# A change to a kernel

A Trainium2 kernel in Tile for eight cores. Each change is traced through the code before it is run; then its result is given, and at the end why.

## The inputs

From the reference program:

~~~python
D_MODEL = 1024
BATCH = 1
SEQ = 1024
DEPTH = 1
CTX_LEN = 256
GRID_W = 64
FOURIER_GROUPS = 4
FOURIER_GROUP_DIM = 128
FOURIER_WIDTH = FOURIER_GROUPS * FOURIER_GROUP_DIM
MLA_HEADS = 8
QK_NOPE_DIM = 64
QK_ROPE_DIM = 32
V_HEAD_DIM = 64
Q_LORA_RANK = 256
KV_LORA_RANK = 128
MIX_WIDTH = FOURIER_WIDTH + MLA_HEADS * V_HEAD_DIM
KV_COL = FOURIER_WIDTH + Q_LORA_RANK
IN_WIDTH = FOURIER_WIDTH + Q_LORA_RANK + KV_LORA_RANK + QK_ROPE_DIM
D_FF = -(-8 * D_MODEL // (3 * 256)) * 256
ROPE_BASE = 10000.0
NORM_EPS = 1e-6
Q_BLOCK = 128
kernel_name = "hybrid_fnet_mla_dit_block"
_drawn_inputs = setup_float32
def setup_float32(seed: int = 0) -> dict:
    key = jax.random.key(0)
    ks = jax.random.split(key, 20)
    f32 = jnp.float32
    def w(k, shape, fan_in):
        return jax.random.normal(k, shape, f32) * fan_in ** -0.5
    def gain(k, shape):
        return 1.0 + 0.1 * jax.random.normal(k, shape, f32)
    return {
        "x": jax.random.normal(ks[0], (BATCH, SEQ, D_MODEL), f32),
        "c": jax.random.normal(ks[1], (BATCH, D_MODEL), f32),
        "ctx": jax.random.normal(ks[2], (BATCH, CTX_LEN, D_MODEL), f32),
        "c_ctx": jax.random.normal(ks[3], (D_MODEL,), f32),
        "w_ada": w(ks[4], (DEPTH, D_MODEL, 6 * D_MODEL), D_MODEL),
        "b_ada": 0.02 * jax.random.normal(ks[5], (DEPTH, 6 * D_MODEL), f32),
        "g_pre_mix": gain(ks[6], (DEPTH, D_MODEL)),
        "g_post_mix": gain(ks[7], (DEPTH, D_MODEL)),
        "g_pre_ffn": gain(ks[8], (DEPTH, D_MODEL)),
        "g_post_ffn": gain(ks[9], (DEPTH, D_MODEL)),
        "w_in": w(ks[10], (DEPTH, D_MODEL, IN_WIDTH), D_MODEL),
        "g_q_a": gain(ks[11], (DEPTH, Q_LORA_RANK)),
        "w_q_b": w(ks[12], (DEPTH, Q_LORA_RANK, MLA_HEADS * (QK_NOPE_DIM + QK_ROPE_DIM)), Q_LORA_RANK),
        "g_kv_a": gain(ks[13], (DEPTH, KV_LORA_RANK)),
        "w_kv_b": w(ks[14], (DEPTH, KV_LORA_RANK, MLA_HEADS * (QK_NOPE_DIM + V_HEAD_DIM)), KV_LORA_RANK),
        "w_fourier": w(ks[15], (DEPTH, FOURIER_GROUPS, FOURIER_GROUP_DIM, FOURIER_GROUP_DIM), FOURIER_GROUP_DIM),
        "w_out": w(ks[16], (DEPTH, MIX_WIDTH, D_MODEL), MIX_WIDTH),
        "w_gate": w(ks[17], (DEPTH, D_MODEL, D_FF), D_MODEL),
        "w_up": w(ks[18], (DEPTH, D_MODEL, D_FF), D_MODEL),
        "w_down": w(ks[19], (DEPTH, D_FF, D_MODEL), D_FF),
    }
def setup_float32(seed=0):
    import zlib
    import numpy as np
    out = dict(_drawn_inputs(seed))
    spreads = {}
    factors = {'ctx': 4.186, 'g_q_a': 8.0}
    for name, (base, spread) in spreads.items():
        noise = np.random.default_rng([zlib.crc32(name.encode()), seed]).standard_normal(out[name].shape)
        drawn = base * np.exp(spread * noise) if base else spread * noise
        out[name] = __import__('jax').numpy.asarray(drawn.astype(out[name].dtype))
    for name, factor in factors.items():
        out[name] = (out[name] * factor).astype(out[name].dtype)
    return out
def setup_inputs():
    return {k: jnp.asarray(v).astype(jnp.bfloat16) for k, v in setup_float32(0).items()}
~~~

## The kernel

This version passes the check below.

~~~python
import math
from contextlib import ExitStack
import numpy as np
import ml_dtypes
import concourse.bass as bass
from concourse import mybir
from concourse.libnrt import PhysicalAddress, get_dma_mask_from_physical, logical_to_physical_core_id
BF = mybir.dt.bfloat16
F32 = mybir.dt.float32
ACT = mybir.ActivationFunctionType
ALU = mybir.AluOpType
AX = mybir.AxisListType
ALL = ("core_a", "core_b", "hbm")
RG = [list(range(8))]
EPS = 1e-6
T, D, F = 1024, 1024, 2816
KT = 8
NF = F // 256
def input_shard_spec():
    return {
        "x": (None, ALL, None),
        "c": (None, ALL),
        "c_ctx": (ALL,),
        "w_ada": (None, ALL, None),
        "ctx": (None, ALL, None),
        "w_kv_b": (None, None, ALL),
        "w_gate": (None, None, "hbm"),
        "w_up": (None, None, "hbm"),
        "w_down": (None, "hbm", None),
    }
def _tables():
    bf = ml_dtypes.bfloat16
    t = np.arange(T)
    ang = 2 * np.pi * ((t[:, None] * t[None, :]) % T) / T
    cs = np.cos(ang) / math.sqrt(T)
    sn = np.sin(ang) / math.sqrt(T)
    dft = np.zeros((8, 128, 8, 256), np.float32)
    for r in range(8):
        for k in range(8):
            dft[r, :, k, 0:128] = cs[k * 128:(k + 1) * 128, r * 128:(r + 1) * 128]
            dft[r, :, k, 128:256] = sn[k * 128:(k + 1) * 128, r * 128:(r + 1) * 128]
    c = np.arange(128)
    ac = 2 * np.pi * ((c[:, None] * c[None, :]) % 128) / 128
    cdft = np.concatenate([np.cos(ac), -np.sin(ac)], axis=1) / math.sqrt(128)
    half = 8
    inv = 10000.0 ** (-np.arange(half, dtype=np.float64) / half)
    row, col = t // 64, t % 64
    ar, acol = row[:, None] * inv[None], col[:, None] * inv[None]
    cos32 = np.concatenate([np.cos(ar), np.cos(ar), np.cos(acol), np.cos(acol)], 1)
    sin32 = np.concatenate([-np.sin(ar), np.sin(ar), -np.sin(acol), np.sin(acol)], 1)
    rope = np.concatenate([cos32, sin32], 1).reshape(8, 128, 64).astype(np.float32)
    ident = np.eye(128, dtype=np.float32)
    consts = np.concatenate([ident, -ident, cdft], axis=1)
    return (dft.reshape(8, 128, 2048).astype(bf), consts.astype(bf), rope)
def _phys(arm, r):
    return logical_to_physical_core_id(arm.logical - arm.logical % 8 + r, arm.node_id_4, trn_type="TRN2")
def _route(arm, r):
    ph = _phys(arm, r)
    pa = PhysicalAddress.from_phys(ph)
    return dict(pid=pa.pnc, routing_id=pa.rid, dma_engine_mask=get_dma_mask_from_physical(arm.pa.phys, ph))
def _engines(arm, src, dst):
    return bin(get_dma_mask_from_physical(_phys(arm, src), _phys(arm, dst))).count("1")
def kernel(tc, ins, outs):
    nc = tc.nc
    out = outs[0]
    V, S, G, P, SY = nc.vector, nc.scalar, nc.gpsimd, nc.tensor, nc.sync
    ET = mybir.EngineType
    dft_np, const_np, rope_np = _tables()
    dft_d = nc.inline_tensor(dft_np, name="dft_tab")
    const_d = nc.inline_tensor(const_np, name="const_tab")
    rope_d = nc.inline_tensor(rope_np, name="rope_tab")
    stack = ExitStack()
    sp = stack.enter_context(tc.sbuf_pool(name="sb", bufs=1))
    ps = stack.enter_context(tc.psum_pool(name="ps", bufs=1))
    def sb(shape, dt, name, **k):
        return sp.tile(shape, dt, name=name, **k)
    def psB(name, dt=F32):
        return ps.tile([128, 512 if dt == F32 else 1024], dt, name=name, tag="B", bufs=8)
    def flat(ap):
        return ap.rearrange("p a b -> p (a b)")
    cin = sb([128, 2], BF, "cin")
    rowsB = sb([59, 128], BF, "rowsB")
    rowsC = sb([24, 128], BF, "rowsC")
    consts = sb([128, 512], BF, "consts")
    ident, nident, cdft = consts[:, 0:128], consts[:, 128:256], consts[:, 256:512]
    x_sb = sb([128, D], BF, "x_sb")
    ctx_sb = sb([32, D], BF, "ctx_sb")
    a1 = sb([128, 2048], BF, "a1", tag="tmp")
    a2 = sb([128, 4096], BF, "a2", tag="w8a")
    w_qkv = [sb([128, 4, 416], BF, f"w_qkv{i}") for i in range(2)]
    w_u = sb([128, KT, 512], BF, "w_u", tag="w8b")
    wq = sb([128, 2, 768], BF, "wq")
    wkv = sb([128, 128], BF, "wkv")
    rope = sb([128, 64], F32, "rope")
    dft = sb([128, KT, 256], BF, "dft")
    wf = sb([128, 4, 128], BF, "wf")
    wout = [sb([128, 4, D], BF, f"wout{i}") for i in range(2)]
    GCH = [(0, 4), (4, 4), (8, 3)]
    gate = [sb([128, KT, n * 128], BF, f"gate{f}") for f, n in GCH]
    up = [sb([128, KT, n * 128], BF, f"up{f}") for f, n in GCH]
    DCH = [(0, 4), (4, 4), (8, 3)]
    modall = sb([128, 9, 32], F32, "modall")
    kvT = sb([128, 8, 160], BF, "kvT")
    K = sb([128, 1280], BF, "K")
    Q = sb([128, T], BF, "Q")
    U = sb([128, 8, 512], BF, "U")
    m8 = sb([128, 9, 32], F32, "m8")
    attn = sb([128, 8, 64], BF, "attn")
    h2P = sb([128, KT, 128], BF, "h2P")
    yrecv = sb([128, D], BF, "yrecv")
    o_all = sb([128, 7, D], BF, "o_all")
    st = sb([128, 32], F32, "st")
    cols = sb([128, 83], F32, "cols")
    Vt = sb([128, 10, 65], BF, "Vt")
    mhalf = sb([128, 1], F32, "mhalf")
    wz = sb([128, 512], BF, "wz")
    ones = sb([128, 1], BF, "ones")
    V.memset(wz[:], 0.0)
    V.memset(st[:], 1.0)
    mxs = sb([128, 8, 3], F32, "mxs")
    G.memset(mxs[:], -3.0e38)
    G.memset(mhalf[:], -0.5)
    G.memset(ones[:], 1.0)
    G.memset(Vt[:, :, 64:65], 1.0)
    G.memset(K[96:128, :], 0.0)
    G.memset(K[96:97, :], 1.0)
    G.memset(Q[96:128, :], 0.0)
    def act_rstd(slot, ss, parts=128):
        G.tensor_scalar(slot, ss, EPS, None, ALU.add)
        G.tensor_tensor(slot, slot, mhalf[0:parts, :], ALU.pow)
    stack.enter_context(tc.manual_schedule(engines=None))
    w_ada, b_ada = ins["w_ada"], ins["b_ada"]
    wi = ins["w_in"][0].rearrange("(k p) c -> p k c", p=128)
    def rows(eng, dst, r0, n, src):
        eng.dma_start(out=dst[r0:r0 + n, :], in_=src.rearrange("(k p) -> k p", p=128))
    th = sb([128, 2], F32, "th")
    SY.dma_start(out=x_sb[:], in_=ins["x"][0])
    S.dma_start(out=cin[:, 0:1], in_=ins["c"][0].rearrange("(p o) -> p o", o=1))
    SY.dma_start(out=cin[:, 1:2], in_=ins["c_ctx"].rearrange("(p o) -> p o", o=1))
    SY.dma_start(out=a1[:], in_=w_ada[0, :, 0:2048])
    S.activation(th[:], st[:, 30:32], ACT.Exp)
    SY.dma_start(out=consts[:], in_=const_d[:, :])
    SY.dma_start(out=ctx_sb[:], in_=ins["ctx"][0])
    SY.dma_start(out=w_qkv[0][:], in_=wi[:, 0:4, 512:928])
    rows(SY, rowsB, 0, 48, b_ada[0])
    rows(SY, rowsB, 48, 8, ins["g_pre_mix"][0])
    rows(SY, rowsB, 56, 1, ins["g_kv_a"][0])
    rows(SY, rowsB, 57, 2, ins["g_q_a"][0])
    pid = SY.partition_id()
    SY.dma_start(out=rope[:], in_=rope_d[bass.ds(pid, 1), :, :].rearrange("o p c -> p (o c)"))
    cc_stack = ExitStack()
    cc = cc_stack.enter_context(tc.collective(
        replica_groups=RG,
        shared_outs=[modall[:, 0:8, :], kvT[:], K[64:96, :], Q[0:96, :], U[:], m8[:, 0:8, :], attn[:], h2P[:], yrecv[:], o_all[:]],
        sems=12))
    (s_mod, s_kv, s_q, s_u, s_m8, s_at, s_h2, s_y, s_o0, s_o1, s_o2, s_o3) = cc.sems
    def warm(n):
        pw = psB("pw")
        for _ in range(n):
            P.matmul(pw[:], lhsT=wz[:, 0:128], rhs=wz[:], start=True, stop=True)
    xh = sb([128, D], BF, "xh", tag="xh")
    ch = sb([32, D], BF, "ch")
    warm(10)
    S.activation(th[:], cin[:], ACT.Exp, scale=-1.0)
    V.tensor_tensor_reduce(out=xh[:], in0=x_sb[:], in1=x_sb[:], scale=1.0 / D, scalar=EPS, op0=ALU.mult, op1=ALU.add,
                           accum_out=st[:, 0:1])
    G.tensor_tensor(st[:, 1:2], st[:, 0:1], mhalf[:], ALU.pow)
    V.tensor_scalar(th[:], th[:], 1.0, None, ALU.add)
    hc = sb([128, 2], F32, "hc")
    V.reciprocal(hc[:], th[:])
    sil = sb([128, 2], BF, "sil")
    V.tensor_tensor(sil[:], hc[:], cin[:], ALU.mult)
    pm1 = psB("pm1")
    for j in range(16):
        P.matmul(pm1[:, j * 2:j * 2 + 2], lhsT=a1[:, j * 128:(j + 1) * 128], rhs=sil[:], start=True, stop=True)
    mod1 = sb([128, 32], F32, "mod1")
    V.tensor_copy(mod1[:], pm1[:, 0:32])
    i_mod = cc.remote_dma_broadcast_einops(modall[:, 0:8, :], mod1[:], remote_sem=s_mod, repeat="R p c -> S p R c")
    warm(5)
    V.tensor_copy(w_qkv[1][0:1, 0, 0:1], mod1[0:1, 0:1])
    SY.dma_start(out=w_qkv[1][:], in_=wi[:, 4:8, 512:928])
    SY.dma_start(out=wq[:], in_=ins["w_q_b"][0].rearrange("(k p) c -> p k c", p=128))
    SY.dma_start(out=wkv[:], in_=ins["w_kv_b"][0])
    SY.dma_start(out=w_u[:], in_=wi[:, :, 0:512])
    SY.dma_start(out=wf[:], in_=ins["w_fourier"][0].rearrange("g c d -> c g d"))
    rows(SY, rowsC, 0, 8, ins["g_pre_ffn"][0])
    rows(SY, rowsC, 8, 8, ins["g_post_mix"][0])
    rows(SY, rowsC, 16, 8, ins["g_post_ffn"][0])
    S.activation(ch[:], ctx_sb[:], ACT.Square, scale=D ** -0.5, accum_out=st[0:32, 2:3])
    act_rstd(st[0:32, 3:4], st[0:32, 2:3], 32)
    V.tensor_scalar(xh[:], x_sb[:], st[:, 1:2], None, ALU.mult)
    xT = sb([128, KT, 128], BF, "xT", tag="xT")
    cT = sb([128, KT, 32], BF, "cT")
    for h in range(2):
        pxt = psB("pxt", BF)
        for k in range(4):
            P.transpose(pxt[:, k * 128:(k + 1) * 128], xh[:, (4 * h + k) * 128:(4 * h + k + 1) * 128], ident)
        (V.tensor_copy, S.copy)[h](flat(xT[:, 4 * h:4 * h + 4, :]), pxt[:, 0:512])
    V.tensor_scalar(ch[:], ctx_sb[:], st[0:32, 3:4], None, ALU.mult)
    prB = psB("prB", BF)
    P.transpose(prB[:, 0:59], rowsB[:], ident[0:59, 0:59])
    V.tensor_copy(cols[:, 0:59], prB[:, 0:59])
    g_pre, g_kv, g_q = cols[:, 48:56], cols[:, 56:57], cols[:, 57:59]
    V.tensor_copy(modall[:, 8, :].rearrange("p (j c) -> p j c", c=2), cols[:, 0:16].unsqueeze(2).to_broadcast([128, 16, 2]))
    V.tensor_scalar(modall[:, 8, 16:32], modall[:, 8, 16:32], 1.0, None, ALU.add)
    G.tensor_copy(m8[:, 8, :], cols[:, 16:48])
    G.tensor_scalar(m8[:, 8, 16:24], m8[:, 8, 16:24], 1.0, None, ALU.add)
    pct = psB("pct", BF)
    for k in range(KT):
        P.transpose(pct[:, k * 32:(k + 1) * 32], ch[:, k * 128:(k + 1) * 128], ident[0:32, 0:32])
    S.copy(flat(cT[:]), pct[:, 0:256])
    warm(6)
    cc.wait_inc(s_mod, i_mod, acquire=[modall[:, 0:8, :]])
    mods = sb([128, 16, 2], F32, "mods")
    V.tensor_reduce(flat(mods[:]), modall[:].rearrange("p r c -> p c r"), AX.X, ALU.add)
    Ac = sb([128, 8, 2], F32, "Ac")
    V.tensor_tensor(Ac[:], mods[:, 8:16, :], g_pre.unsqueeze(2).to_broadcast([128, 8, 2]), ALU.mult)
    hT = sb([128, KT, 128], BF, "hT", tag="hT")
    hcT = sb([128, KT, 32], BF, "hcT")
    hcf = sb([128, KT, 32], F32, "hcf")
    G.tensor_tensor(hcf[:], cT[:], Ac[:, :, 1:2].to_broadcast([128, 8, 32]), ALU.mult)
    G.tensor_tensor(hcT[:], hcf[:], mods[:, 0:8, 1:2].to_broadcast([128, 8, 32]), ALU.add)
    for k in range(KT):
        if k in (2, 5, 7):
            S.activation(hT[:, k, :], xT[:, k, :], ACT.Identity, bias=mods[:, k, 0:1], scale=Ac[:, k, 0:1])
        else:
            V.tensor_scalar(hT[:, k, :], xT[:, k, :], Ac[:, k, 0:1], mods[:, k, 0:1], ALU.mult, ALU.add)
    pkv = psB("pkv")
    for k in range(KT):
        P.matmul(pkv[:, 0:160], lhsT=hT[:, k, :], rhs=w_qkv[k // 4][:, k % 4, 256:416], start=(k == 0), stop=(k == KT - 1))
    pkc = psB("pkc")
    for k in range(KT):
        P.matmul(pkc[0:32, 0:160], lhsT=hcT[:, k, :], rhs=w_qkv[k // 4][:, k % 4, 256:416], start=(k == 0), stop=(k == KT - 1))
    pqa = []
    for c in range(2):
        pqa.append(psB("pqa"))
        for k in range(KT):
            P.matmul(pqa[c][:, 0:128], lhsT=w_qkv[k // 4][:, k % 4, c * 128:(c + 1) * 128], rhs=hT[:, k, :],
                     start=(k == 0), stop=(k == KT - 1))
    kvn = sb([128, 160], BF, "kvn")
    kvc = sb([32, 160], BF, "kvc")
    qaT = sb([128, 2, 128], BF, "qaT")
    sqq = sb([128, 2, 128], BF, "sqq")
    jq = sb([128, 512], F32, "jq", tag="jq")
    S.activation(jq[:, 0:128], pkv[:, 0:128], ACT.Square, scale=128 ** -0.5, accum_out=st[:, 4:5])
    S.activation(jq[0:32, 128:256], pkc[0:32, 0:128], ACT.Square, scale=128 ** -0.5, accum_out=st[0:32, 5:6])
    G.tensor_scalar(st[:, 6:8], st[:, 4:6], EPS, None, ALU.add)
    G.tensor_tensor(st[:, 6:8], st[:, 6:8], mhalf[:].to_broadcast([128, 2]), ALU.pow)
    cosb, sinb = rope[:, 0:32], rope[:, 32:64]
    t1 = sb([128, 32], F32, "t1")
    t2 = sb([128, 2, 2, 8], F32, "t2")
    kr4 = pkv[:, 128:160].rearrange("p (a h e) -> p a h e", a=2, h=2)
    sn4 = sinb.rearrange("p (a h e) -> p a h e", a=2, h=2)
    V.tensor_tensor(t1[:], pkv[:, 128:160], cosb, ALU.mult)
    V.tensor_tensor(t2[:, :, 0, :], kr4[:, :, 1, :], sn4[:, :, 0, :], ALU.mult)
    V.tensor_tensor(t2[:, :, 1, :], kr4[:, :, 0, :], sn4[:, :, 1, :], ALU.mult)
    V.tensor_tensor(kvn[:, 128:160], t1[:], t2[:].rearrange("p a h e -> p (a h e)"), ALU.add)
    V.tensor_copy(kvc[:, 128:160], pkc[0:32, 128:160])
    V.tensor_scalar(qaT[:, 0, :], pqa[0][:, 0:128], g_q[:, 0:1], None, ALU.mult)
    S.activation(sqq[:, 0, :], pqa[0][:, 0:128], ACT.Square)
    V.tensor_scalar(kvn[:, 0:128], pkv[:, 0:128], st[:, 6:7], None, ALU.mult)
    V.tensor_scalar(kvc[:, 0:128], pkc[0:32, 0:128], st[0:32, 7:8], None, ALU.mult)
    S.activation(qaT[:, 1, :], pqa[1][:, 0:128], ACT.Copy, scale=g_q[:, 1:2])
    S.activation(sqq[:, 1, :], pqa[1][:, 0:128], ACT.Square)
    mine_kv = sb([128, 160], BF, "mine_kv")
    mine_kr = sb([96, 160], BF, "mine_kr")
    wq3 = wq[:].rearrange("p k (h c) -> p k h c", c=96)
    pt = psB("pt", BF)
    P.transpose(pt[64:96, 256:384], kvn[:, 128:160], ident)
    P.transpose(pt[:, 0:128], kvn[:, 0:128], ident)
    pss = psB("pss")
    for c in range(2):
        P.matmul(pss[:, 0:1], lhsT=sqq[:, c, :], rhs=ones[:], start=(c == 0), stop=(c == 1))
    V.tensor_scalar(st[:, 8:9], pss[:, 0:1], 1.0 / 256, EPS, ALU.mult, ALU.add)
    P.transpose(pt[64:96, 384:416], kvc[:, 128:160], ident[0:32, 0:32])
    P.transpose(pt[:, 128:160], kvc[:, 0:128], ident[0:32, 0:32])
    V.tensor_scalar(mine_kv[:], pt[:, 0:160], g_kv, None, ALU.mult)
    S.copy(mine_kr[64:96, :], pt[64:96, 256:416])
    G.tensor_tensor(st[:, 9:10], st[:, 8:9], mhalf[:], ALU.pow)
    pqr = psB("pqr")
    for k in range(2):
        P.matmul(pqr[:, 0:256], lhsT=qaT[:, k, :], rhs=wq3[:, k, :, 64:96], start=(k == 0), stop=(k == 1))
    pqn = psB("pqn")
    for k in range(2):
        P.matmul(pqn[:], lhsT=qaT[:, k, :], rhs=wq3[:, k, :, 0:64], start=(k == 0), stop=(k == 1))
    i_kv = cc.remote_dma_broadcast_einops(kvT[:], mine_kv[:], remote_sem=s_kv, repeat="R p c -> S p R c")
    i_kv += cc.remote_dma_broadcast_einops(K[64:96, :].rearrange("p (r c) -> p r c", r=8), mine_kr[64:96, :],
                                           remote_sem=s_kv, repeat="R p c -> S p R c")
    G.tensor_copy(dft[0:1, 0, 0:1], mine_kv[0:1, 0:1])
    SY.dma_start(out=dft[:], in_=dft_d[bass.ds(pid, 1), :, :].rearrange("o p (k c) -> p (o k) c", c=256))
    qs = sb([128, 8, 96], BF, "qs")
    rq = st[:, 9:10]
    S.activation(qs[:, :, 0:64], pqn[:].rearrange("p (h c) -> p h c", c=64), ACT.Copy, scale=rq)
    qt1 = sb([128, 8, 32], F32, "qt1")
    qt2 = sb([128, 8, 2, 2, 8], F32, "qt2")
    pr3 = pqr[:, 0:256].rearrange("p (h c) -> p h c", c=32)
    V.tensor_tensor(qt1[:], pr3, rope[:, 0:32].unsqueeze(1).to_broadcast([128, 8, 32]), ALU.mult)
    sn5 = rope[:, 32:64].rearrange("p (a b e) -> p a b e", a=2, b=2)
    q5 = pr3.rearrange("p h (a b e) -> p h a b e", a=2, b=2)
    for b in range(2):
        V.tensor_tensor(qt2[:, :, :, b, :], q5[:, :, :, 1 - b, :],
                        sn5[:, :, b, :].unsqueeze(1).to_broadcast([128, 8, 2, 8]), ALU.mult)
    V.tensor_tensor(qt1[:], qt1[:], qt2[:].rearrange("p h a b e -> p h (a b e)"), ALU.add)
    S.activation(qs[:, :, 64:96], qt1[:], ACT.Copy, scale=rq)
    pu = psB("pu")
    def u_mm(ks):
        for k in ks:
            P.matmul(pu[:], lhsT=hT[:, k, :], rhs=w_u[:, k, :], start=(k == 0), stop=(k == KT - 1))
    u_mm(range(5))
    mine_q = sb([96, 8, 128], BF, "mine_q")
    for h2 in range(2):
        pqt = psB("pqt", BF)
        for h in range(4):
            P.transpose(pqt[0:96, h * 128:(h + 1) * 128], qs[:, 4 * h2 + h, :], ident)
        if h2 == 1:
            u_mm(range(5, 8))
        (V.tensor_copy, S.copy)[h2](flat(mine_q[:, 4 * h2:4 * h2 + 4, :]), pqt[0:96, 0:512])
    i_q = cc.remote_dma_broadcast_einops(Q[0:96, :].rearrange("p (r c) -> p r c", r=8), mine_q[:],
                                         remote_sem=s_q, rearrange="R p S c -> S p R c")
    wo = ins["w_out"][0].rearrange("(k p) c -> p k c", p=128)
    wg = ins["w_gate"][0].rearrange("(k p) c -> p k c", p=128)
    wu = ins["w_up"][0].rearrange("(k p) c -> p k c", p=128)
    wd = ins["w_down"][0].rearrange("(k p) c -> p k c", p=128)
    def load_gu(i):
        f, n = GCH[i]
        SY.dma_start(out=gate[i][:], in_=wg[:, :, f * 128:(f + n) * 128])
        SY.dma_start(out=up[i][:], in_=wu[:, :, f * 128:(f + n) * 128])
    mine_u = sb([128, 512], BF, "mine_u")
    V.tensor_copy(mine_u[:], pu[:])
    i_u = cc.remote_dma_broadcast_einops(U[:], mine_u[:], remote_sem=s_u, repeat="R p c -> S p R c")
    V.tensor_copy(a2[0:1, 0:1], mine_q[0:1, 0, 0:1])
    SY.dma_start(out=a2[:], in_=w_ada[0, :, 2048:6144])
    for i in range(2):
        SY.dma_start(out=wout[i][:], in_=wo[:, i * 4:i * 4 + 4, :])
    cc.wait_inc(s_kv, i_kv, acquire=[kvT[:], K[64:96, :]])
    kflat = flat(kvT[:])
    pka, pkb, pkc2 = psB("pka"), psB("pkb"), psB("pkc2")
    for pk_, o, n, eng in ((pka, 0, 512, V.tensor_copy), (pkb, 512, 512, S.copy), (pkc2, 1024, 256, V.tensor_copy)):
        P.matmul(pk_[0:64, 0:n], lhsT=wkv[:, 0:64], rhs=kflat[:, o:o + n], start=True, stop=True)
        eng(K[0:64, o:o + n], pk_[0:64, 0:n])
    pv = [psB("pv0"), psB("pv1")]
    for j in range(10):
        P.matmul(pv[j // 8][:, (j % 8) * 64:(j % 8 + 1) * 64], lhsT=kflat[:, j * 128:(j + 1) * 128], rhs=wkv[:, 64:128],
                 start=(j % 8 == 0), stop=True, skip_group_check=True)
    S.copy(Vt[:, 0:8, 0:64], pv[0][:].rearrange("p (j c) -> p j c", c=64))
    S.copy(Vt[:, 8:10, 0:64], pv[1][:, 0:128].rearrange("p (j c) -> p j c", c=64))
    mdft = sb([128, 4, 256], BF, "mdft")
    fA = sb([128, 4, 256], BF, "fA")
    mixT = sb([128, KT, 128], BF, "mixT")
    def f_weights(g2):
        pmc = psB("pmc")[:, 0:512]
        for gg in range(2):
            for q in range(2):
                P.matmul(pmc[:, gg * 256 + q * 128:gg * 256 + (q + 1) * 128], lhsT=cdft[:, q * 128:(q + 1) * 128],
                         rhs=wf[:, g2 * 2 + gg, :], start=True, stop=True)
        V.tensor_copy(flat(mdft[:, g2 * 2:g2 * 2 + 2, :]), pmc[:])
    pfs = {}
    def f_quarter(g, q):
        if q == 0:
            pfs[g] = psB("pf")
        for r in (2 * q, 2 * q + 1):
            P.matmul(pfs[g][:, 0:256], lhsT=U[:, r, g * 128:(g + 1) * 128], rhs=dft[:, r, :], start=(r == 0), stop=(r == 7))
        if q == 3:
            V.tensor_copy(fA[:, g, :], pfs[g][:, 0:256])
    def f_time(g):
        for q in range(4):
            f_quarter(g, q)
    def f_chan():
        pf2 = psB("pf2")[:, 0:512]
        for g in range(4):
            for q in range(2):
                P.matmul(pf2[:, g * 128:(g + 1) * 128], lhsT=mdft[:, g, q * 128:(q + 1) * 128],
                         rhs=fA[:, g, q * 128:(q + 1) * 128], start=(q == 0), stop=(q == 1))
        S.copy(flat(mixT[:, 0:4, :]), pf2[:])
    f_weights(0)
    f_weights(1)
    prC = psB("prC", BF)
    P.transpose(prC[:, 0:24], rowsC[:], ident[0:24, 0:24])
    V.tensor_copy(cols[:, 59:83], prC[:, 0:24])
    g_pf, g_pm, g_po = (cols[:, 59 + 8 * i:67 + 8 * i] for i in range(3))
    warm(3)
    cc.wait_inc(s_q, i_q, acquire=[Q[0:96, :]])
    sc = (64 + 32) ** -0.5
    mxb = sb([128, 8], BF, "mxb")
    rec = sb([128, 8], F32, "rec")
    mine_at = sb([128, 8, 64], BF, "mine_at")
    pr2s = {}
    pas, prs = {}, {}
    def s_tile(t):
        qq = Q[0:96, t * 128:(t + 1) * 128]
        pas[t] = [psB("pa") for _ in range(2)]
        for i in range(2):
            P.matmul(pas[t][i][:], lhsT=qq, rhs=K[0:96, i * 512:(i + 1) * 512], start=True, stop=True)
    def s_rest(g):
        prs[g] = psB("pr2")
        for i in range(2):
            P.matmul(prs[g][:, i * 256:(i + 1) * 256], lhsT=Q[0:96, (2 * g + i) * 128:(2 * g + i + 1) * 128],
                     rhs=K[0:96, 1024:1280], start=True, stop=True)
    def s_restred(g):
        V.tensor_reduce(mxs[:, 2 * g:2 * g + 2, 2], prs[g][:].rearrange("p (t c) -> p t c", t=2), AX.X, ALU.max)
    def s_red(t):
        for i in range(2):
            V.tensor_reduce(mxs[:, t, i:i + 1], pas[t][i][:], AX.X, ALU.max)
    def max_bf(g):
        V.tensor_reduce(mxb[:, 2 * g:2 * g + 2], mxs[:, 2 * g:2 * g + 2, :], AX.X, ALU.max)
    def max_row(g):
        pmr = psB("pmr")
        for i in range(2):
            t = 2 * g + i
            P.matmul(pmr[96:128, i * 128:(i + 1) * 128], lhsT=mxb[:, t:t + 1].to_broadcast([128, 32]), rhs=nident,
                     start=True, stop=True, tile_position=(0, 96))
        S.copy(Q[96:128, g * 256:(g + 1) * 256], pmr[96:128, 0:256])
    pos, pes = {}, {}
    def st_pair(g, j):
        pst = psB("pst")
        for i in range(2):
            P.matmul(pst[:, i * 256:(i + 1) * 256], lhsT=K[:, (2 * j + i) * 128:(2 * j + i + 1) * 128],
                     rhs=Q[:, g * 256:(g + 1) * 256], start=True, stop=True)
        pe = sb([128, 2, 2, 128], BF, "pexp", bufs=6)
        S.activation(pe[:].rearrange("p a b c -> p (a b c)"), pst[:], ACT.Exp, scale=sc)
        pes[(g, j)] = pe
    def pv_pair(g, j):
        b = g // 3
        if b not in pos:
            pos[b] = psB("po")
        po, pe, o = pos[b], pes[(g, j)], (g % 3) * 130
        for jj in range(2):
            for i in range(2):
                P.matmul(po[:, o + i * 65:o + (i + 1) * 65], lhsT=pe[:, jj, i, :], rhs=Vt[:, 2 * j + jj, :],
                         start=(j == 0 and jj == 0 and i == 0), stop=(j == 4 and jj == 1), skip_group_check=True)
    def finish(b):
        n, t0 = ((6, 0), (2, 6))[b]
        po3 = pos[b][:, 0:n * 65].rearrange("p (h c) -> p h c", c=65)
        V.reciprocal(rec[:, t0:t0 + n], po3[:, :, 64])
        V.tensor_tensor(mine_at[:, t0:t0 + n, :], po3[:, :, 0:64],
                        rec[:, t0:t0 + n].unsqueeze(2).to_broadcast([128, n, 64]), ALU.mult)
    OPS = dict(S=s_tile, D=s_red, R=s_rest, r=s_restred, N=max_bf, M=max_row, F=f_time, Z=finish)
    def run(seq):
        for it in seq.split():
            a = [int(ch_) for ch_ in it[1:]]
            if it[0] in "JP":
                (st_pair if it[0] == "J" else pv_pair)(*a)
            else:
                OPS[it[0]](*a)
    SHIFT, SAFE, NQ = 72.0, 146.0, T
    ksq = sb([96, 1280], BF, "ksq")
    qsq = sb([96, T], BF, "qsq")
    G.tensor_tensor(ksq[:], K[0:96, :], K[0:96, :], ALU.mult)
    G.tensor_tensor(qsq[:], Q[0:96, :], Q[0:96, :], ALU.mult)
    def sub_max(g):
        psub = psB("psub")
        for i in range(4):
            P.matmul(psub[:, i * 64:(i + 1) * 64], lhsT=Q[:, (4 * g + i) * 128:(4 * g + i + 1) * 128], rhs=K[:, 0:64],
                     start=True, stop=True)
        V.tensor_reduce(msub[:, 4 * g:4 * g + 4], psub[:, 0:256].rearrange("p (t c) -> p t c", t=4), AX.X, ALU.max)
        V.tensor_scalar(mxb[:, 4 * g:4 * g + 4], msub[:, 4 * g:4 * g + 4], SHIFT / sc, None, ALU.add)
    def sub_row(g):
        for h in range(2):
            pmr = psB("pmr")
            for i in range(2):
                t = 4 * g + 2 * h + i
                P.matmul(pmr[96:128, i * 128:(i + 1) * 128], lhsT=mxb[:, t:t + 1].to_broadcast([128, 32]), rhs=nident,
                         start=True, stop=True, tile_position=(0, 96))
            o = g * 512 + h * 256
            (S.copy, V.tensor_copy)[h](Q[96:128, o:o + 256], pmr[96:128, 0:256])
    fpos, fpes = {}, {}
    def fast_st(g, j):
        pst = psB("pst")
        P.matmul(pst[:], lhsT=K[:, j * 128:(j + 1) * 128], rhs=Q[:, g * 512:(g + 1) * 512], start=True, stop=True)
        pe = sb([128, 512], BF, "pexp", bufs=6)
        S.activation(pe[:], pst[:], ACT.Exp, scale=sc)
        fpes[(g, j)] = pe
    def fast_pv(g, j):
        if j == 0:
            fpos[g] = psB("po")
        for i in range(4):
            P.matmul(fpos[g][:, i * 65:(i + 1) * 65], lhsT=fpes[(g, j)][:, i * 128:(i + 1) * 128], rhs=Vt[:, j, :],
                     start=(j == 0 and i == 0), stop=(j == 9), skip_group_check=True)
    def fast_finish(g):
        po3 = fpos[g][:, 0:260].rearrange("p (h c) -> p h c", c=65)
        V.reciprocal(rec[:, 4 * g:4 * g + 4], po3[:, :, 64])
        V.tensor_tensor(mine_at[:, 4 * g:4 * g + 4, :], po3[:, :, 0:64],
                        rec[:, 4 * g:4 * g + 4].unsqueeze(2).to_broadcast([128, 4, 64]), ALU.mult)
    def fast(g, seq):
        for it in seq.split():
            if it[0] == "f":
                f_quarter(int(it[1]), int(it[2]))
            else:
                (fast_st if it[0] == "J" else fast_pv)(g, int(it[1]))
    msub = sb([128, 8], F32, "msub")
    sub_max(0)
    warm(2)
    sub_row(0)
    sub_max(1)
    fast(0, "J0 J1")
    sub_row(1)
    cc.wait_inc(s_u, i_u, acquire=[U[:]])
    fast(0, "J2 P0 J3 P1 J4 P2 f00 J5 P3 J6 P4 f01 J7 P5")
    pn = psB("pn")
    for j in range(10):
        P.matmul(pn[:, j:j + 1], lhsT=ksq[:, j * 128:(j + 1) * 128], rhs=ones[0:96, :], start=True, stop=True)
    for t in range(8):
        P.matmul(pn[:, 16 + t:17 + t], lhsT=qsq[:, t * 128:(t + 1) * 128], rhs=ones[0:96, :], start=True, stop=True)
    kx = sb([128, 1], BF, "kx")
    kmax = sb([128, 1], F32, "kmax")
    w1 = sb([128, 8], F32, "w1")
    w2 = sb([128, 8], F32, "w2")
    okb = sb([128, 2, 8], F32, "okb")
    cnt = sb([128, 1], F32, "cnt")
    cntb = sb([128, 1], BF, "cntb")
    flag = sb([1, 1], mybir.dt.int32, "flag")
    V.tensor_reduce(kmax[:], pn[:, 0:10], AX.X, ALU.max)
    V.tensor_scalar(kx[:], kmax[:], 1.02, None, ALU.mult)
    V.tensor_scalar(w1[:], msub[:], SAFE / sc, None, ALU.add)
    V.tensor_tensor(w2[:], w1[:], w1[:], ALU.mult)
    V.tensor_scalar(okb[:, 0, :], w1[:], 0.0, None, ALU.is_ge)
    fast(0, "J8 P6")
    pk = psB("pk")
    P.matmul(pk[:, 0:128], lhsT=kx[:].to_broadcast([128, 128]), rhs=ident, start=True, stop=True)
    V.tensor_reduce(kmax[:], pk[:, 0:128], AX.X, ALU.max)
    V.tensor_scalar(w1[:], pn[:, 16:24], kmax[:], None, ALU.mult)
    V.tensor_tensor(okb[:, 1, :], w1[:], w2[:], ALU.is_le)
    V.tensor_tensor(w1[:], okb[:, 0, :], okb[:, 1, :], ALU.mult)
    V.tensor_reduce(cnt[:], w1[:], AX.X, ALU.add)
    V.tensor_copy(cntb[:], cnt[:])
    fast(0, "J9 P7 P8")
    fast(1, "J0 J1")
    fast(0, "P9")
    fast_finish(0)
    fast(1, "J2 P0 f02")
    pc = psB("pc")
    P.matmul(pc[0:1, 0:1], lhsT=cntb[:], rhs=ones[:], start=True, stop=True)
    V.tensor_copy(flag[:], pc[0:1, 0:1])
    fast(1, "J3 P1 J4 P2")
    okv = nc.values_load(flag[0:1, 0:1], min_val=0, max_val=1024)
    pm2 = psB("pm2")
    for j in range(32):
        P.matmul(pm2[:, j:j + 1], lhsT=a2[:, j * 128:(j + 1) * 128], rhs=sil[:, 0:1], start=True, stop=True)
    mod2 = sb([128, 32], F32, "mod2")
    V.tensor_copy(mod2[:], pm2[:, 0:32])
    i_m8 = cc.remote_dma_broadcast_einops(m8[:, 0:8, :], mod2[:], remote_sem=s_m8, repeat="R p c -> S p R c")
    fast(1, "J5 P3 J6 P4 f03 J7 P5 J8 P6 J9 P7 P8 P9")
    fast_finish(1)
    run("F1 F2 F3")
    with tc.If(okv < NQ):
        for g in range(4):
            run(f"S{2 * g} S{2 * g + 1} R{g} D{2 * g} D{2 * g + 1} r{g} N{g} M{g} " +
                " ".join(f"J{g}{j} P{g}{j}" for j in range(5)))
            if g in (2, 3):
                finish(g - 2)
    i_at = cc.remote_dma_broadcast_einops(attn[:], mine_at[:], remote_sem=s_at, rearrange="R p S c -> S p R c")
    S.copy(gate[0][0:1, 0, 0:1], mine_at[0:1, 7, 0:1])
    for i in range(3):
        load_gu(i)
    cc.wait_inc(s_m8, i_m8, acquire=[m8[:, 0:8, :]])
    mods2 = sb([128, 32], F32, "mods2")
    V.tensor_reduce(mods2[:], m8[:].rearrange("p r c -> p c r"), AX.X, ALU.add)
    gcol = sb([128, 16], BF, "gcol")
    G.tensor_tensor(gcol[:, 0:8], mods2[:, 0:8], g_pm, ALU.mult)
    G.tensor_tensor(gcol[:, 8:16], mods2[:, 24:32], g_po, ALU.mult)
    Bf = mods2[:, 8:16]
    Af = sb([128, 8], F32, "Af")
    G.tensor_tensor(Af[:], mods2[:, 16:24], g_pf, ALU.mult)
    Gm = sb([128, D], BF, "Gm")
    Gf = sb([128, D], BF, "Gf")
    def g_mm(i):
        pg = [psB("pg") for _ in range(2)]
        for b in range(8):
            j = i * 4 + b
            P.matmul(pg[b // 4][:, (b % 4) * 128:(b % 4 + 1) * 128], lhsT=gcol[:, j:j + 1].to_broadcast([128, 128]),
                     rhs=ident, start=True, stop=True)
        return pg
    def g_evac(dst, pg):
        for n in range(2):
            (V.tensor_copy, S.copy)[n](dst[:, n * 512:(n + 1) * 512], pg[n][:])
    cc.wait_inc(s_at, i_at, acquire=[attn[:]])
    for h in range(2):
        pat = psB("pat", BF)
        for i in range(2):
            P.transpose(pat[:, i * 128:(i + 1) * 128], flat(attn[:, 4 * h + 2 * i:4 * h + 2 * i + 2, :]), ident)
        (V.tensor_copy, S.copy)[h](flat(mixT[:, 4 + 2 * h:6 + 2 * h, :]), pat[:, 0:256])
    g_evac(Gm, g_mm(0))
    YS = [slice(n * 256, (n + 1) * 256) for n in range(4)]
    pys = [psB(f"py{n}")[:, 0:h.stop - h.start] for n, h in enumerate(YS)]
    def wo_mm(n, ks):
        for k in ks:
            P.matmul(pys[n], lhsT=mixT[:, k, :], rhs=wout[k // 4][:, k % 4, YS[n]], start=(k == 4), stop=(k == 3))
    wo_mm(0, range(4, 8))
    wo_mm(1, range(4, 8))
    f_chan()
    wo_mm(2, range(4, 8))
    wo_mm(3, range(4, 8))
    for n in range(4):
        wo_mm(n, range(4))
    x1 = sb([128, D], F32, "x1")
    yg = sb([128, D], F32, "yg", tag="tmp")
    jk = sb([128, 512], F32, "jk", tag="jq")
    HS = [slice(n * 512, (n + 1) * 512) for n in range(2)]
    def two_rstd(slot, a, b):
        G.tensor_scalar(slot, b, EPS, a, ALU.add, ALU.add)
        G.tensor_tensor(slot, slot, mhalf[:], ALU.pow)
    xh2 = sb([128, D], BF, "xh2", tag="xh")
    def y_sq(n):
        S.activation(jk[:, 0:256], pys[n], ACT.Square, scale=D ** -0.5, accum_out=st[:, 10 + n:11 + n])
    def y_gain(n):
        V.tensor_tensor(yg[:, YS[n]], pys[n], Gm[:, YS[n]], ALU.mult)
    def yg_sq(n):
        S.activation(jk[:], yg[:, HS[n]], ACT.Square, scale=D ** -0.5, accum_out=st[:, 14 + n:15 + n])
    def yg_x(n):
        V.tensor_tensor_reduce(out=xh2[:, HS[n]], in0=yg[:, HS[n]], in1=x_sb[:, HS[n]], scale=2.0 / D, scalar=0.0,
                               op0=ALU.mult, op1=ALU.add, accum_out=st[:, 18 + n:19 + n])
    def residual(n):
        V.scalar_tensor_tensor(x1[:, HS[n]], yg[:, HS[n]], rm, x_sb[:, HS[n]], ALU.mult, ALU.add)
    rm, c2, b2, v2, r2 = (st[:, i:i + 1] for i in (23, 16, 20, 21, 17))
    y_gain(0)
    y_sq(0)
    y_gain(1)
    y_sq(1)
    yg_x(0)
    G.tensor_scalar(rm, st[:, 10:11], EPS, st[:, 11:12], ALU.add, ALU.add)
    y_sq(2)
    y_sq(3)
    y_gain(2)
    y_gain(3)
    G.tensor_scalar(rm, st[:, 12:13], st[:, 13:14], rm, ALU.add, ALU.add)
    G.tensor_tensor(rm, rm, mhalf[:], ALU.pow)
    yg_sq(0)
    yg_x(1)
    yg_sq(1)
    warm(6)
    pgf = g_mm(2)
    warm(4)
    V.tensor_scalar(b2, st[:, 18:19], st[:, 19:20], None, ALU.add)
    residual(0)
    V.tensor_scalar(c2, st[:, 14:15], st[:, 15:16], None, ALU.add)
    V.scalar_tensor_tensor(v2, c2, rm, b2, ALU.mult, ALU.add)
    V.scalar_tensor_tensor(v2, v2, rm, st[:, 0:1], ALU.mult, ALU.add)
    V.tensor_scalar(v2, v2, EPS, None, ALU.max)
    G.tensor_tensor(r2, v2, mhalf[:], ALU.pow)
    residual(1)
    S.activation(xh2[:, HS[0]], x1[:, HS[0]], ACT.Copy, scale=r2)
    V.tensor_scalar(xh2[:, HS[1]], x1[:, HS[1]], r2, None, ALU.mult)
    h2T = sb([128, KT, 128], BF, "h2T", tag="hT")
    for k0, n in ((0, 4), (4, 1), (5, 3)):
        px2 = psB("px2", BF)
        for k in range(k0, k0 + n):
            P.transpose(px2[:, (k - k0) * 128:(k - k0 + 1) * 128], xh2[:, k * 128:(k + 1) * 128], ident)
        for k in range(k0, k0 + n):
            src = px2[:, (k - k0) * 128:(k - k0 + 1) * 128]
            if k < 5:
                V.tensor_scalar(h2T[:, k, :], src, Af[:, k:k + 1], Bf[:, k:k + 1], ALU.mult, ALU.add)
            else:
                S.activation(h2T[:, k, :], src, ACT.Identity, bias=Bf[:, k:k + 1], scale=Af[:, k:k + 1])
    g_evac(Gf, pgf)
    for arm in tc.SwitchCoreId([ET.Pool], n=128):
        cc.remote_dma(h2P[:], h2T[:], remote_sem=s_h2, **_route(arm, (arm.logical % 8) ^ 1))
    cc.wait_inc(s_h2, 16, acquire=[h2P[:]])
    down = [sb([128, n, D], BF, f"down{f}", tag=tg) for (f, n), tg in zip(DCH, ("w8a", "w8b", "w6"))]
    S.copy(down[0][0:1, 0, 0:1], h2T[0:1, 7, 0:1])
    for i, (f, n) in enumerate(DCH):
        SY.dma_start(out=down[i][:], in_=wd[:, f:f + n, :])
    hm = sb([128, 2, NF, 128], BF, "hm")
    def gu(t, f0, n):
        src = (h2T, h2P)[t]
        pg_, pu_ = psB("pg_"), psB("pu_")
        for dst, w in ((pg_, gate), (pu_, up)):
            for i in range(n):
                f = f0 + i
                for k in range(KT):
                    P.matmul(dst[:, i * 128:(i + 1) * 128], lhsT=w[f // 4][:, k, (f % 4) * 128:(f % 4 + 1) * 128],
                             rhs=src[:, k, :], start=(k == 0), stop=(k == KT - 1))
        sg = sb([128, 512], F32, "sg", bufs=2)
        S.activation(sg[:, 0:n * 128], pg_[:, 0:n * 128], ACT.Silu)
        V.tensor_tensor(flat(hm[:, t, f0:f0 + n, :]), sg[:, 0:n * 128], pu_[:, 0:n * 128], ALU.mult)
    gu(0, 0, 4)
    gu(1, 0, 4)
    gu(1, 4, 4)
    gu(1, 8, 3)
    gu(0, 4, 4)
    def dn(t, py_, n):
        for f in range(NF):
            P.matmul(py_[:, 0:512], lhsT=hm[:, t, f, :], rhs=down[f // 4][:, f % 4, HS[n]],
                     start=(f == 0), stop=(f == NF - 1 and t == 1))
    ysend = sb([128, D], BF, "ysend", tag="xT")
    for n in range(2):
        pyp = psB("pyp")
        dn(1, pyp, n)
        (V.tensor_copy, S.copy)[n](ysend[:, HS[n]], pyp[:, 0:512])
    gu(0, 8, 3)
    for arm in tc.SwitchCoreId([ET.Pool], n=128):
        cc.remote_dma(yrecv[:], ysend[:], remote_sem=s_y, **_route(arm, (arm.logical % 8) ^ 1))
    cc.wait_inc(s_y, 16, acquire=[yrecv[:]])
    yg2 = sb([128, D], F32, "yg2", tag="tmp")
    for n in range(2):
        py2 = psB("py2")
        dn(0, py2, n)
        P.matmul(py2[:, 0:512], lhsT=ident, rhs=yrecv[:, HS[n]], start=False, stop=True)
        S.activation(jk[:], py2[:, 0:512], ACT.Square, scale=D ** -0.5, accum_out=st[:, 24 + n:25 + n])
        V.tensor_tensor(yg2[:, HS[n]], py2[:, 0:512], Gf[:, HS[n]], ALU.mult)
    two_rstd(st[:, 26:27], st[:, 24:25], st[:, 25:26])
    o_sb = [sb([128, 512], BF, f"o_sb{n}") for n in range(2)]
    osems = ((s_o0, s_o1), (s_o2, s_o3))
    for n in range(2):
        V.scalar_tensor_tensor(o_sb[n][:], yg2[:, HS[n]], st[:, 26:27], x1[:, HS[n]], ALU.mult, ALU.add)
    o3 = out[0].rearrange("(r p) f -> p r f", p=128)
    for n in range(2):
        hs = HS[n]
        for arm in tc.SwitchCoreId([ET.Pool, ET.SP], n=128):
            me = arm.logical % 8
            if me:
                cc.remote_dma(o_all[:, me - 1, hs], o_sb[n][:], remote_sem=osems[n][me // 4], **_route(arm, 0))
            else:
                SY.dma_start(out=out[0, 0:128, hs], in_=o_sb[n][:])
                cc.wait_inc(osems[n][0], sum(_engines(arm, r, 0) for r in range(1, 4)), acquire=[o_all[:, 0:3, hs]])
                SY.dma_start(out=o3[:, 1:4, hs], in_=o_all[:, 0:3, hs])
                cc.wait_inc(osems[n][1], sum(_engines(arm, r, 0) for r in range(4, 8)), acquire=[o_all[:, 3:7, hs]])
                SY.dma_start(out=o3[:, 4:8, hs], in_=o_all[:, 3:7, hs])
    cc_stack.close()
    stack.close()
~~~

## The check

Each version is built for the chip and then run in the instruction-level simulator with its race detector on. The run must end, and the outputs must be finite and agree with the reference within bounds. A version can fail by a data race, a semaphore race, a deadlock, NaN or inf, wrong values, a read of memory that it has not written, or a refusal by the build. The simulator fills memory that was never written with NaN and refuses most reads of bytes that still belong to an earlier tile. Tile gives a tile its slot at its first write; tiles of one tag take their slots in the order in which the code first writes them, while other ready work may be reordered; a deadlock over slots is found when the kernel is built. The race detector takes semaphore waits and drains, with what follows from them, as order. Queue order serves between TensorE's matmuls and transposes, except in the row-tile case below; on another engine it does not order a compute instruction's write after an earlier compute instruction's read, whatever the distance. It also counts as data races, when nothing orders them, two engines on one PSUM bank and 32-partition quadrant, reads included; two matmuls from different row tiles of one tiling mode into one bank and quadrant; and two Pool instructions in which different Q7 cores both read or both write the same 16 partitions, the cores being counted from each operand's start partition. A wait on an engine's compute instruction covers its earlier compute instructions. Most reads of SBUF or PSUM bytes last written under another tensor's name are refused, padding included.

## Change 1, to the kernel above

~~~diff
--- before.py
+++ after.py
@@ -332,6 +332,8 @@
     SY.dma_start(out=a2[:], in_=w_ada[0, :, 2048:6144])
     for i in range(2):
         SY.dma_start(out=wout[i][:], in_=wo[:, i * 4:i * 4 + 4, :])
+    SY.dma_start(out=gate[0][:], in_=wg[:, :, 0:512])
+    SY.dma_start(out=up[0][:, 0:4, :], in_=wu[:, 0:4, 0:512])
     cc.wait_inc(s_kv, i_kv, acquire=[kvT[:], K[64:96, :]])
     kflat = flat(kvT[:])
     pka, pkb, pkc2 = psB("pka"), psB("pkb"), psB("pkc2")
@@ -353,15 +355,17 @@
             for q in range(2):
                 P.matmul(pmc[:, gg * 256 + q * 128:gg * 256 + (q + 1) * 128], lhsT=cdft[:, q * 128:(q + 1) * 128],
                          rhs=wf[:, g2 * 2 + gg, :], start=True, stop=True)
-        V.tensor_copy(flat(mdft[:, g2 * 2:g2 * 2 + 2, :]), pmc[:])
+        (V.tensor_copy, S.copy)[g2](flat(mdft[:, g2 * 2:g2 * 2 + 2, :]), pmc[:])
     pfs = {}
     def f_quarter(g, q):
         if q == 0:
             pfs[g] = psB("pf")
         for r in (2 * q, 2 * q + 1):
             P.matmul(pfs[g][:, 0:256], lhsT=U[:, r, g * 128:(g + 1) * 128], rhs=dft[:, r, :], start=(r == 0), stop=(r == 7))
-        if q == 3:
-            V.tensor_copy(fA[:, g, :], pfs[g][:, 0:256])
+        if q == 3 and g == 0:
+            f_copy(g)
+    def f_copy(g):
+        V.tensor_copy(fA[:, g, :], pfs[g][:, 0:256])
     def f_time(g):
         for q in range(4):
             f_quarter(g, q)
@@ -378,7 +382,7 @@
     P.transpose(prC[:, 0:24], rowsC[:], ident[0:24, 0:24])
     V.tensor_copy(cols[:, 59:83], prC[:, 0:24])
     g_pf, g_pm, g_po = (cols[:, 59 + 8 * i:67 + 8 * i] for i in range(3))
-    warm(3)
+    warm(1)
     cc.wait_inc(s_q, i_q, acquire=[Q[0:96, :]])
     sc = (64 + 32) ** -0.5
     mxb = sb([128, 8], BF, "mxb")
@@ -549,9 +553,12 @@
             if g in (2, 3):
                 finish(g - 2)
     i_at = cc.remote_dma_broadcast_einops(attn[:], mine_at[:], remote_sem=s_at, rearrange="R p S c -> S p R c")
-    S.copy(gate[0][0:1, 0, 0:1], mine_at[0:1, 7, 0:1])
-    for i in range(3):
+    S.copy(up[0][0:1, 4, 0:1], mine_at[0:1, 7, 0:1])
+    SY.dma_start(out=up[0][:, 4:8, :], in_=wu[:, 4:8, 0:512])
+    for i in (1, 2):
         load_gu(i)
+    for g in range(1, 4):
+        f_copy(g)
     cc.wait_inc(s_m8, i_m8, acquire=[m8[:, 0:8, :]])
     mods2 = sb([128, 32], F32, "mods2")
     V.tensor_reduce(mods2[:], m8[:].rearrange("p r c -> p c r"), AX.X, ALU.add)
~~~

### Trace

1. The hunks in order.
- Hunk 1 adds two SY loads: `gate[0]` whole, and `up[0][:, 0:4, :]`. They come after the `wout` loads and before the `s_kv` wait.
- Hunk 2 sends the second `mdft` evacuation to ScalarE. It also splits `fA` evacuation into `f_copy`, run inside `f_quarter` only for g=0.
- Hunk 3 cuts `warm(3)` to `warm(1)`, still one `psB("pw")` tile of tag B.
- Hunk 4 moves the marker copy from `gate[0]` to `up[0][0:1, 4, 0:1]`, loads `up[0][:, 4:8, :]`, runs `load_gu` for 1 and 2 only, and calls `f_copy(1..3)` after the `i_at` broadcast.

2. Hunk 1, shapes and names. `wg` and `wu` are bound just after `i_q`, above the new lines. `GCH[0]` is (0, 4), so `load_gu(0)` read columns 0:512 of all eight k; the new `gate[0]` load reads `wg[:, :, 0:512]`, the same [128, 8, 512]. For `up[0]`, k 0:4 is loaded now and k 4:8 in hunk 4, both from columns 0:512. Together all 8 × 512 elements per partition are written, from the right source rows.

3. Does anything else own those bytes earlier? `gate` and `up` are created with their own names and no `tag=`, in a pool of one buffer per name. The tags `tmp`, `w8a`, `w8b`, `xT`, `xh`, `hT` and `jq` do not include them. An early write therefore meets no prior tile and no prior reader. The removed `S.copy(gate[0]...)` only delayed the load, and nothing read that element before the DMA overwrote it. No tile is added, so SBUF space is unchanged.

4. The new marker. `S.copy(up[0][0:1, 4, 0:1], mine_at[0:1, 7, 0:1])` writes partition 0, k=4, column 0, outside the first DMA's k 0:4. The DMA of k 4:8 follows and overwrites it, a write after write on one tile, which Tile tracks. `mine_at[:, 7]` is written by `fast_finish(1)` (query tiles 4..7), and again by `finish(1)` when the branch is taken. Both precede the copy. The final value is the DMA's, so `gu` reads weights and no marker value.

5. Queue order on SY. The two early loads wait for no marker and no earlier tile of their own, and stand behind the `a2` and `wout` loads. The later `up[0]` load waits for the marker, and `load_gu(1)`, `load_gu(2)` and the `down` loads come behind it. Nothing that produces `mine_at` needs a DMA behind that point, so no cycle forms. No semaphore of `cc.sems` is touched.

6. Hunk 2, `mdft`. With g2=0 VectorE copies `mdft[:, 0:2, :]`; with g2=1 `S.copy` takes `mdft[:, 2:4, :]`, flattened to 512 columns from a 512-column F32 `pmc`. ScalarE may read PSUM and write bf16 to SBUF. The two `pmc` tiles are separate B slots, hence separate banks, so the two engines do not meet in one. `f_chan` reads `mdft` much later.

7. `f_copy` calls. `f_quarter(0, 3)` is reached by `f03` in `fast(1, ...)`, where `q == 3 and g == 0` holds, so `fA[:, 0, :]` is written there. `run("F1 F2 F3")` runs four quarters for each of g=1, 2 and 3 without a copy; the loop `for g in range(1, 4)` then writes `fA[:, 1..3, :]`. `f_chan` comes after both, so every `fA` element it reads has been written. The name `f_copy` is bound in `kernel` before the first call. Each pf bank keeps its own sums: each group is 8 matmuls with `start` at r=0, in a bank no other group uses.

8. Does the delay overfill tag B? Three `pf` tiles now live across `tc.If`. The bank count is 8. Just before the branch, `fpos[0]`, `fpos[1]`, `pn`, `pk`, `pc`, `pm2` and `pfs[0]` have all had their last readers issued, so three are held.
- g=0: `S0 S1` take four `pa`, `R0` one `pr2`: 3 + 4 + 1 = 8, which fits exactly. `M0` needs a `pmr`, and `D0`, `D1`, `r0` come before it and free five.
- J/P phase: 3 `pf` + one `po` + the `pst` tiles, each `pst` freed by its own Exp. That fits.
- g=1: `po` (b = 0 for g 0..2) is live, so 3 + 1 + four `pa` = 8, and `R1`'s `pr2` would be a ninth.

9. Following that ninth tile: `prs[1]` is first written by a TensorE matmul, which must wait until a `pa` is released. The first release comes from `D2`, two `V.tensor_reduce` over `pas[2]`. `D2` stands after `R1` in the text, but on VectorE. Its inputs are the `S2` matmuls, ahead of `R1` on TensorE; VectorE work ahead of it is `D0 D1 r0 N0` and earlier, none of which waits on `R1`. The chain is S2 → D2 → release → R1 → r1, with no edge back. The check's statement says that tiles of one tag keep their write order while other ready work may be reordered, and `D2` is ready. So this is a stall and no cycle.

10. The other trips. g=2 repeats g=1: 3 + 1 + 4, then `R2` after `D4`. `finish(0)` then frees `po`. g=3: 3 + 4 + 1 = 8 again, and `po` for b=1 comes after the reductions. `pexp` with six buffers is untouched. A builder that placed instructions of all engines strictly in text order would refuse g=1, and the printed lines do not show `manual_schedule`'s internals; this stays the residual risk.

11. After the branch. `f_copy(1..3)` runs on VectorE before the `mods2` reduce and before the first later B tiles (`pat`, `pg`). The `pf` banks are free again before `pys` takes four and `pf2` one. Tile orders each `pf` copy after its matmuls, and no other engine touches a `pf` bank between them, so the PSUM bank rule in the Trainium skill's PSUM page, which forbids two engines on one bank and quadrant at the same time, is kept.

12. Hunk 3. `warm(1)` writes one matmul to a tile that nothing reads; only timing changes.

13. Weighing. Data, indices, operands and semaphores all close. The riskiest new access is the `pr2` write at g=1 and g=2 with three `pf` banks held. It is closed by `V.tensor_reduce(mxs[:, t, i:i + 1], pas[t][i][:], ...)`, which depends only on matmuls ahead of it. The forecast is a pass, with a build-time slot deadlock as the main alternative.

Verdict before the run: it passes the check (chance of passing: 73 in 100).

### Result

The version deadlocked.

~~~text
concourse.bass_interp.DeadlockException: Deadlock detected!
Tile pa_795 (needed by I-794, BassTileConditionalBlock from kernel.py::549) is waiting for a slot of tag 'B' of pool 'ps' (bufs=8); only 3 of that tag's slots are held (by pf_767, pf_776, pf_785), but this control-flow block can't start until as many are free as its body uses.
If the tiles on a line above must be live at the same time, raise bufs= for their tag or give some of them another tag.
Core 0, ins I-1065, InstRemoteDMABroadcastHostgenTriggerAnt from kernel.py::555 deadlocked waiting for instruction I-995, InstTensorTensor from kernel.py::439 to complete in instruction I-1065
Core 0, ins I-1065, InstRemoteDMABroadcastHostgenTriggerAnt from kernel.py::555 deadlocked waiting for instruction I-1064, InstTensorTensor from kernel.py::439 to complete in instruction I-1065
Core 0, ins I-1065, InstRemoteDMABroadcastHostgenTriggerAnt from kernel.py::555 deadlocked waiting for instruction I-794, BassTileConditionalBlock from kernel.py::549 to start in instruction I-1065
Core 0, ins I-1066, InstTensorCopy from kernel.py::556 deadlocked waiting for instruction I-1064, InstTensorTensor from kernel.py::439 to complete in instruction I-1066
Core 0, ins I-1066, InstTensorCopy from kernel.py::556 deadlocked waiting for instruction I-794, BassTileConditionalBlock from kernel.py::549 to start in instruction I-1066
Core 0, ins I-1067, InstDMACopy from kernel.py::557 deadlocked waiting for instruction I-1066, InstTensorCopy from kernel.py::556 to complete in instruction I-1067
Core 0, ins I-1067, InstDMACopy from kernel.py::557 deadlocked waiting for instruction I-794, BassTileConditionalBlock from kernel.py::549 to start in instruction I-1067
Core 0, ins I-1068, InstDMACopy from kernel.py::326 deadlocked waiting for instruction I-1067, InstDMACopy from kernel.py::557 to start in instruction I-1068
[cut]
~~~

## Trying a fix

The message says that `pa_795`, needed by conditional block I-794, waits for a slot of tag B: only `pf_767`, `pf_776` and `pf_785` hold slots of the 8, yet the block cannot start until as many are free as its body uses. Change 1 limits the copy in `f_quarter` to `g == 0` and puts `f_copy(1..3)` behind `tc.If`, while `run("F1 F2 F3")` stays before it. Five slots are free. At g=1 the body has one `po`, four `pa` and one `pr2`, six at least. The copies that free `pf` stand behind the block. A stall inside the body cannot help, since entry itself is refused. No `pf` may live across the branch. Copying before it would put the three copies ahead of the send again; moving the matmuls behind the send keeps the deferral. The list is cut at I-1068.

~~~diff
--- before.py
+++ after.py
@@ -546,5 +546,4 @@
     fast(1, "J5 P3 J6 P4 f03 J7 P5 J8 P6 J9 P7 P8 P9")
     fast_finish(1)
-    run("F1 F2 F3")
     with tc.If(okv < NQ):
         for g in range(4):
@@ -558,4 +557,5 @@
     for i in (1, 2):
         load_gu(i)
+    run("F1 F2 F3")
     for g in range(1, 4):
         f_copy(g)
~~~

No `pf` tile holds a slot at the branch, so the block can find all 8 free, as in the passing kernel. Behind the send, three `pf` tiles are written and then copied, before `pg` and `pat` ask for slots. `U` and `dft` have no later writer, and `fA` is still complete before `f_chan`. The remaining risk is a fault in the early `gate[0]` and `up[0]` loads that the deadlock hid; their bytes have no earlier owner, so a pass is expected. Chance of passing: 91 in 100.

The patched version passed the check.

The pass confirms that the block starts once no `pf` is held; the patched version was not run on a chip. This cures the fault for the check, keeping the late copies and early loads. It gives up running the 24 `F1 F2 F3` matmuls ahead of the branch. "No `pf` may live across the branch" is too strong: a body using at most five slots could start beside three. Copying before the branch is another place.

## Why change 1 failed

Before the change, `if q == 3:` in `f_quarter` copied every group's `pf` to `fA` ahead of `with tc.If(okv < NQ):`, so no `pf` tile stayed held at that line.

On a chip. The build stops while the instructions are being ordered, so no program exists and nothing reaches a chip.

The trace in hindsight. Step 9 went wrong, having reached the right place. Step 8 had counted three `pf` as held, and the ninth tile at g=1. Step 9 then closed it as "a stall and no cycle", assuming that a `pa` released by `D2` inside the block could serve `pr2` while the block was running. Step 13 repeats the error where it says that the `pr2` write is closed by the `V.tensor_reduce` in the block.

Step 10's alternative, strict text order over all engines, is not the mechanism reported. Step 11's claim that `f_copy` frees the `pf` banks before later tiles need them holds only if the block can start. In the patched version it can, and the three groups are both written and copied after it.

To carry over. When a change moves the last reader of a PSUM tile past a `tc.If` whose body does not use that tile, add the slots still held by such tiles to the number of that tag's slots that the block body uses and compare the sum with `bufs`; by the message here, that many must be free before the block starts. If the reader has to stay late, the tile's first write can move past the block with it.
